# A change to a kernel

A Trainium2 kernel in raw Bass. Each change is traced through the code before it is run; then its result is given, and at the end why.

## The inputs

From the reference program:

~~~python
D_MODEL = 1024
BATCH = 1
SEQ = 512
DEPTH = 2
D_CONV = D_MODEL
CONV_WIDTH = 3
RET_HEADS = 4
RET_QK_DIM = 128
RET_V_DIM = 256
RET_QK = RET_HEADS * RET_QK_DIM
RET_V = RET_HEADS * RET_V_DIM
CHUNK = 128
ROPE_BASE = 10000.0
D_FF = 4 * D_MODEL
EPS = 1e-6
MAX_START = 1024
IN_SIZES = (D_CONV, D_CONV, D_CONV, RET_QK, RET_QK, RET_V, RET_V, D_MODEL, D_MODEL)
D_IN = 3 * D_CONV + 2 * RET_QK + 2 * RET_V + 2 * D_MODEL
DEPTH_2 = 1
GRID_W = 64
CTX_LEN = 256
N_MIXERS = 2
N_MOD = 6
NORM_EPS = 1e-6
NA_HEADS = 16
NA_HEAD_DIM = D_MODEL // NA_HEADS
NA_WIN_H = 8
NA_WIN_W = 16
HY_FILTER_WIDTH = 64
HY_EMB_DIM = 33
HY_BANDS = (HY_EMB_DIM - 1) // 2
HY_SHORT_WIDTH = 3
HY_DECAY_TARGET = 1e-2
HY_SHORT_DECAY_PCT = 0.3
HY_LONG_DECAY_PCT = 1.5
D_FF_2 = 2816
FFN_CONV_WIDTH = 3
_drawn_inputs = setup_inputs
def setup_inputs(seed=0):
    out = dict(first_inputs(seed))
    for name, value in second_inputs(seed + 1).items():
        if name != "x":
            out[name + "_2"] = value
    return out
def setup_inputs(seed=0):
    import zlib
    import numpy as np
    out = dict(_drawn_inputs(seed))
    spreads = {}
    factors = {'ret_norm': 6.576,
     'norm_final': 2.727,
     'l0_norm1_2': 7.842,
     'l0_na_q_gain_2': 8.0,
     'l0_na_k_gain_2': 8.0,
     'l0_na_rpb_2': 8.0,
     'l0_ffn_conv_b_2': 31.567,
     'l0_norm2_2': 8.0}
    for name, (base, spread) in spreads.items():
        noise = np.random.default_rng([zlib.crc32(name.encode()), seed]).standard_normal(out[name].shape)
        drawn = base * np.exp(spread * noise) if base else spread * noise
        out[name] = __import__('jax').numpy.asarray(drawn.astype(out[name].dtype))
    for name, factor in factors.items():
        out[name] = (out[name] * factor).astype(out[name].dtype)
    return out
~~~

## The kernel

This version passes the check below. Parts that the changes do not touch are left out, as marked.

~~~python
from contextlib import ExitStack
import numpy as np
import concourse.bass as bass
from concourse import mybir
F32 = mybir.dt.float32
F32R = mybir.dt.float32r
I32 = mybir.dt.int32
ACT = mybir.ActivationFunctionType
ALU = mybir.AluOpType
AX_X = mybir.AxisListType.X
P = 128
D = 1024
DT = D // P
S = 512
# ... lines 15 to 40 left out
JOB_FF = JOB_O + O_JOBS
FF_GROUP_JOBS = 2 * DT
LAYER_JOBS = JOB_FF + FF_GROUPS * FF_GROUP_JOBS
# ... lines 44 to 66 left out
NH, HD = 16, 64
# ... lines 68 to 89 left out
OWN_V = [[(VA, slice(0, 64)), (VC, slice(0, P))], [(VC, slice(0, P)), (VE, slice(64, P))]]
FAST = ((0, 1), (0, 2), (0, 3), (1, 1), (1, 2))
FAST_JOBS = {L * LAYER_JOBS + JOB_FF + g * FF_GROUP_JOBS + 2 * j: (L, g, j)
             for L, g in FAST for j in range(DT // 2)}
PAIR_OF = {n: i for i, n in enumerate(sorted(FAST_JOBS))}
# ... lines 95 to 97 left out
PIECES = ("A11", "S3", "S2", "S4", "A12", "S1", "A22")
PLACE = {"A11": 0, "S3": 1, "S2": 2, "S4": 3, "A12": 4, "S1": 6, "A22": 7}
# ... lines 100 to 144 left out
def build(nc, x, ctx_in, weights, mod_weights, params, positions, decay, key_mask, rpb, block_ones, ident, out):
# ... lines 146 to 149 left out
    with ctx:
# ... lines 151 to 244 left out
        ps = ctx.enter_context(nc.psum_tensor("ps", [P, 8, 512], F32))
# ... lines 246 to 252 left out
        SUM_OF_BANK = {"S3": 5, "S4": 5, "S2": 6, "S1": 6}
# ... lines 254 to 327 left out
        item_ready = {kind: sem(f"item_{kind}_ready") for kind in ("kc", "k", "q")}
        vt_ready = sem("vt_ready")
        v_mm = sem("v_mm")
        v_ready = sem("v_ready")
        bias_cleared = sem("bias_cleared")
        bias_ready = sem("bias_ready")
        s_ready = sem("s_ready")
        min_ready = sem("min_ready")
        exp_ready = sem("exp_ready")
        inv_ready = sem("inv_ready")
        prob_ready = sem("prob_ready")
        turned = sem("turned")
        pt_ready = sem("pt_ready")
        weighed = sem("weighed")
        o_split = sem("o_split")
        piece_summed = {piece: sem(f"{piece}_summed") for piece in ("S1", "S2", "S3", "S4")}
        piece_high = {piece: sem(f"{piece}_high") for piece in PIECES if piece != "A22"}
        piece_low = {piece: sem(f"{piece}_low") for piece in PIECES if piece != "A22"}
        piece_used = {piece: sem(f"{piece}_used") for piece in PIECES if piece != "S4"}
        first_copied = sem("first_copied")
        second_kept = sem("second_kept")
        third_kept = sem("third_kept")
        c22_added = sem("c22_added")
        c21_added = sem("c21_added")
        diff_ready = sem("diff_ready")
        diff_scaled = sem("diff_scaled")
        t_whole = sem("t_whole")
        t_high = sem("t_high")
        t_ready = sem("t_ready")
        e_squared = sem("e_squared")
        conv_ready = sem("conv_ready")
        out_stored = sem("out_stored")
        by_group = mod[:, :].rearrange("p (g s w) -> p g s w", s=MOD_GROUP, w=2)
        def vector(which, m=0, who=0):
            if who:
                return mod_ctx[:, (which * DT + m) * 2:(which * DT + m) * 2 + 1]
            at_tile = MOD_ORDER.index(which * DT + m)
            return mod[:, at_tile * 2:at_tile * 2 + 1]
        def all_of(which, who=0):
            if who:
                return mod_ctx[:, 2 * which * DT:2 * (which + 1) * DT].rearrange(
                    "p (g s w) -> p g s w", s=MOD_CTX, w=2)[:, :, :, 0]
            if which < 2:
                g = which * DT // MOD_CTX
                return by_group[:, g:g + DT // MOD_CTX, 0:MOD_CTX, 0]
            first = MOD_ORDER.index(which * DT)
            return mod[:, 2 * first:2 * (first + DT)].rearrange("p (g s w) -> p g s w", s=MOD_CTX, w=2)[:, :, :, 0]
        def by_tile(ap, first, count, offset=0):
            return ap[:, offset + 2 * first:offset + 2 * (first + count)].rearrange("p (s w) -> p s w", w=2)[:, :, 0]
        def by_column(ap):
            return ap.rearrange("p (r c) -> p c r", c=GRID_W)
        def g_kept(m):
            return early[:, m, :] if m < EARLY_G else Cf[:, m, :]
        def centered(tile):
            return Cf[:, 6 + tile % 2, :]
        def qk_place(job):
            return (job % 2) * RH + job // 2
        def v_columns(tile):
            return slice(tile // TOK * V_WIDE, (tile // TOK + 1) * V_WIDE)
        def in_columns(ap):
            return ap.rearrange("p (c r) -> p c r", r=GRID_H)
        def job_of(T, kind):
            return ATT_JOB + 3 * T + ("k", "q", "v").index(kind)
        def ctx_values(T):
            return ps[:, CTX_BANK, CTX:2 * CTX] if T else ps[:, OUT_BANK, 0:CTX]
        def ctx_sums(T):
            return ps[:, CTX_BANK, CTX:2 * CTX] if T else ps[:, SUM_BANK, 0:CTX]
        def place(piece, pair):
            return PLACE[piece] + (2 * (pair % 2) if piece == "S4" else 0)
        def raw_of(piece, n):
            block, half = {"A11": (0, 0), "A12": (0, 1), "A22": (1, 1)}[piece]
            return w_raw[:, (n + block) % RING, half * V_WIDE:(half + 1) * V_WIDE]
        def sum_place(piece, n):
            if FAST_JOBS[n][2] == 0 or piece == "S1":
                return set_lo_f[:, place(piece, PAIR_OF[n]), :]
            return ps[:, SUM_OF_BANK[piece], :]
        def halves(ap):
            return ap.rearrange("p (a n) -> p a n", n=HALF_T)
        def free_of(engine, piece, n):
            j, i = FAST_JOBS[n][2], PAIR_OF[n]
            if j == 0:
                engine.wait_ge(jobs_done, n + place(piece, i) // 2 + 1)
            elif piece == "S4":
                engine.wait_ge(jobs_done, n + 2)
            else:
                engine.wait_ge(piece_used[piece], i)
        def head_bias(head, kind):
            o = (head % BIAS_SLOTS) * BIAS_LEN + kind * KEYS
            own = bias[:, o:o + KEYS]
            return bass.AP(tensor=own.tensor, offset=own.offset,
                           ap=[list(own.ap[0]), [BIAS_SLOTS * BIAS_LEN - o, 2], [1, KEYS]])
        block = ctx.enter_context(nc.Block())
        @block.sync
        def _(sp):
            for j in range(X_PARTS):
                part, cols = slice(j * X_PART, (j + 1) * X_PART), slice(0, BLK)
                if j == 0:
                    sp.dma_start(X[:, 0, :], x[:, 0, :]).then_inc(first_tile_loaded, 16)
                    sp.dma_start(w_raw[:, 0, 0:V_WIDE], weights[0][:, 0:V_WIDE]).then_inc(first_weights_loaded, 16)
                    part, cols = slice(1, X_PART), slice(V_WIDE, BLK)
                sp.dma_start(X[:, part, :], x[:, part, :]).then_inc(x_loaded[j], 16)
                sp.dma_start(w_raw[:, j, cols], weights[j][:, cols]).then_inc(w_loaded[j], 16)
                if j == 1:
                    sp.dma_start(z_pos[:, :], positions).then_inc(positions_loaded, 16)
            def load_rounds(first, last):
                with sp.Fori(first, last) as i:
                    for q in range(RING):
                        sp.wait_ge(w_lo_ready, i * RING + (q - RING + 1))
                        sp.dma_start(w_raw[:, q, :], weights[i * RING + q]).then_inc(w_loaded[q], 16)
            def load(n):
                before = n - RING
                if before - before % 2 in PAIR_OF:
                    if before % 2 == 0:
                        sp.wait_ge(w_lo_ready, before + 2)
                        sp.wait_ge(piece_summed["S1"], PAIR_OF[before] + 1)
                else:
                    sp.wait_ge(w_lo_ready, before + 1)
                sp.dma_start(w_raw[:, n % RING, :], weights[n]).then_inc(w_loaded[n % RING], 16)
            sp.wait_ge(first_low, 2)
            done = 1
            for L, g in FAST:
                start = (L * LAYER_JOBS + JOB_FF + g * FF_GROUP_JOBS) // RING + 1
                if start > done:
                    load_rounds(done, start)
                for n in range(start * RING, start * RING + DT):
                    load(n)
                done = start + DT // RING
            load_rounds(done, ATT_ROUND)
            def load_reach(head):
                if head + 2 < NH:
                    sp.wait_ge(bias_ready, head + 1)
                    sp.dma_start(toeplitz[:, head % 2, :], rpb[head + 2]).then_inc(toep_loaded[head % 2], 16)
            for n in range(ATT_JOB, ATT_JOB + 2 * RING - 1):
                load(n)
            for T in range(TILES):
                n = ATT_JOB + 3 * T + 2 * RING - 1
                load(n)
                load_reach(2 * T)
                load(n + 1)
                load_reach(2 * T + 1)
                load(n + 2)
            load(WO_JOB + 2 * RING - 1)
            load_rounds(WO_ROUND + 2, ROUNDS)
            for m in range(DT):
                if m == DT - 1:
                    sp.wait_ge(last_half, 1)
                    sp.dma_start(out[:, m, 0:S // 2], X[:, m, 0:S // 2]).then_inc(out_stored, 16)
# ... lines 475 to 481 left out
        def _(pool):
            def low(n, q, hi=None, lo=None, first=False):
# ... lines 484 to 486 left out
                for c in range(V_WIDE if first else 0, BLK, LOW_COLS):
                    last = nc.gpsimd.tensor_tensor(lo[:, c:c + LOW_COLS], w_raw[:, q, c:c + LOW_COLS],
# ... lines 489 to 494 left out
            def piece_lows(piece, n):
# ... lines 496 to 498 left out
                if piece == "S2":
# ... lines 500 to 504 left out
                for c in range(0, V_WIDE, LOW_COLS):
                    last = nc.gpsimd.tensor_tensor(set_lo[:, s, c:c + LOW_COLS], whole[:, c:c + LOW_COLS],
# ... lines 507 to 513 left out
            for L in range(DEPTH):
# ... lines 515 to 525 left out
                for g in range(FF_GROUPS):
# ... lines 527 to 530 left out
                    for piece in ("A11", "S2", "A12", "S4", "A22"):
                        piece_lows(piece, n)
                    for j in range(DT // 2):
                        m = n + 2 * j
                        if j:
                            piece_lows("S1", m)
# ... lines 537 to 544 left out
            def head_biases(head):
# ... lines 546 to 551 left out
                for kind in range(3):
# ... lines 553 to 555 left out
                    last = nc.gpsimd.tensor_tensor(
# ... lines 557 to 576 left out
        def _(pe):
            def product(dst, w, xs, start, stop, joined=False):
                for a, (l, r) in enumerate(((0, 0), (0, 1), (1, 0))):
# ... lines 580 to 609 left out
            def fast_pair(n, part):
# ... lines 611 to 620 left out
                elif part == 7:
                    quarter("S3", n, c21, T(T3), start=True)
                elif part == 6:
                    pe.wait_ge(first_copied, i + 1)
                    quarter("S2", n, c12, T(T2))
# ... lines 626 to 628 left out
                elif part == 5:
                    pe.wait_ge(second_kept, i + 1)
                    quarter("S1", n, c12, T(T1))
# ... lines 632 to 637 left out
            def turn_mod(L, g):
# ... lines 639 to 645 left out
                for s, src in enumerate(summed):
# ... lines 647 to 771 left out
            for L in range(DEPTH):
# ... lines 773 to 791 left out
                for g in range(FF_GROUPS):
# ... lines 793 to 795 left out
                    if (L, g) in FAST:
# ... lines 797 to 799 left out
                        for j, m in enumerate(pairs):
# ... lines 801 to 845 left out
            def dense(T, kind, first, last):
                n = job_of(T, kind)
                if first == 0:
                    pe.wait_ge(w_lo_ready, n + 1)
                    if kind == "k" and T:
                        pe.wait_ge(sq_ready["q"], T)
                    if kind == "q" and T:
                        pe.wait_ge(vt_ready, 2 * T)
                    if kind == "v":
                        pe.wait_ge(sq_ready["k"], T + 1)
                for k in range(first, last):
                    if T == 0 and kind == "k":
                        pe.wait_ge(tiles_ready, ATT_TILE + (k + 1))
                    mm = product(ps[:, n % 2, :], weight_tiles(n, k), (H_hi[:, k, :], H_lo[:, k, :]),
                                 k == 0, k == DT - 1)
                if last == DT:
                    mm.then_inc(jobs_done, 1)
# ... lines 863 to 872 left out
                    pe.wait_ge(root_ready["kc"], T + 1)
                dst = ctx_values(T) if kind == "v" else ps[:, CTX_BANK, 0:CTX]
                for k in range(DT):
                    if T == 0 and kind == "k":
                        pe.wait_ge(hc_ready, k + 1)
                    mm = product(dst, weight_tiles(n, k), (HC_hi[:, k, :], HC_lo[:, k, :]), k == 0, k == DT - 1)
                mm.then_inc(ctx_mm, 1)
            def head_sums(T, kind):
                pe.wait_ge(sq_ready[kind], T + 1)
                if kind == "kc":
                    dst, src = ctx_sums(T), sq_kc
                    pe.wait_ge(vt_ready, 2 * T)
                elif kind == "k":
                    dst, src = ps[:, SUM_BANK, :], sq_k
                    pe.wait_ge(v_ready, 2 * T)
                    if T == 0:
                        pe.wait_ge(root_ready["kc"], 1)
                else:
                    dst, src = ps[:, SUM_BANK, :], sq_q
                    pe.wait_ge(root_ready["k"], T + 1)
                nc.tensor.matmul(dst, block_sb[:, :], src[:, :], start=True, stop=True).then_inc(sum_ready[kind], 1)
            def turn_values(T, part):
                if part == 0:
                    pe.wait_ge(vt_ready, 2 * T + 2)
                    pe.wait_ge(root_ready["q"], T + 1)
                else:
                    pe.wait_ge(v_ready, 2 * T + 1)
                for c, tile in enumerate(range(4) if part == 0 else range(4, 7)):
                    if tile < len(V_STARTS):
                        src = vt[:, V_STARTS[tile]:V_STARTS[tile] + P]
                    else:
                        src = vt_ctx[:, (tile - 5) * P:(tile - 4) * P]
                    mm = nc.tensor.transpose(ps[:, SUM_BANK, c * P:(c + 1) * P], src, ident_sb[:, :])
                mm.then_inc(v_mm, 1)
            def scores(g):
                T, i = divmod(g, STEPS)
                if i == 0:
                    for kind in ("k", "q", "kc"):
                        pe.wait_ge(item_ready[kind], T + 1)
                if g:
                    pe.wait_ge(min_ready, 2 * g)
                step = S - KEY0[i]
                first = (T % 2) * HEAD_KEYS + KEY0[i]
                for a, (l, r) in enumerate(((0, 0), (0, 1), (1, 0))):
                    for head in range(2):
                        rows = slice(HD * head, HD * head + HD)
                        mm = nc.tensor.matmul(
                            ps[:, SCORE_BANKS[head], :], (q_hi, q_lo)[l][rows, T % 2, i * P:(i + 1) * P],
                            (k_hi, k_lo)[r][rows, first:first + 2 * step].rearrange("p (a n) -> p a n", n=step)[:, :, 0:KEYS],
                            start=a == 0, stop=a == 2)
                        if a == 2:
                            mm.then_inc(s_ready, 1)
            def turn(g, head):
                pe.wait_ge(prob_ready, 2 * g + head + 1)
                if 2 * g + head:
                    pe.wait_ge(pt_ready, 2 * g + head)
                for c, at_col in enumerate(CHUNK_COLS[g % STEPS]):
                    mm = nc.tensor.transpose(ps[:, TURN_BANK, c * P:(c + 1) * P], prob[:, head, at_col:at_col + P],
                                             ident_sb[:, :])
                mm.then_inc(turned, 1)
            def weigh(T, side):
                pe.wait_ge(pt_ready, 2 * (STEPS * T + 2 * side + 2))
                if side == 0:
                    pe.wait_ge(v_ready, 2 * T + 2)
                    if T:
                        pe.wait_ge(o_split, T)
                o0 = side * 2 * P
                cols = [slice(HD * head, HD * head + HD) for head in range(2)]
                for c, tile in enumerate((VX0, VX1, SHARED_V[side])):
# ... lines 942 to 952 stand in the diff
                    pe.wait_ge(w_lo_ready, WO_JOB + m + 1)
                    if m == 0:
                        pe.wait_ge(sq_ready["q"], TILES)
                    else:
                        pe.wait_ge(vt_ready, 2 * TILES)
                    if m == 3:
                        pe.wait_ge(v_ready, 2 * TILES)
                for k in range(first, last):
                    pe.wait_ge(o_split, k + 1)
                    mm = product(ps[:, m, :], weight_tiles(WO_JOB + m, k), (B_hi[:, k, :], A_lo[:, k, :]),
                                 k == 0, k == DT - 1)
                if last == DT:
                    mm.then_inc(jobs_done, 1)
            def output_ahead(first, last):
                if first == 0:
                    pe.wait_ge(w_lo_ready, WO_JOB + WO_AHEAD + 1)
                    pe.wait_ge(min_ready, 2 * STEPS * TILES)
                for k in range(first, last):
                    pe.wait_ge(o_split, k + 1)
                    mm = product(ps[:, WO_BANK, :], (wo_hi[:, k * P:(k + 1) * P], wo_lo[:, k * P:(k + 1) * P]),
                                 (B_hi[:, k, :], A_lo[:, k, :]), k == 0, k == DT - 1)
                if last == DT:
                    mm.then_inc(jobs_done, 1)
            def up_shifts(n, k):
                for q in range(2):
                    for part, w in enumerate(weight_tiles(n + q, k)):
                        mm = nc.tensor.matmul(ps[:, SHIFT_BANK + q, 0:2], w, shift_parts[:, k, :],
                                              start=k == 0 and part == 0, stop=k == DT - 1 and part == 1)
                if k == DT - 1:
                    mm.then_inc(shift_mm, 1)
            def pair_job(n, q0, ready, counted, hi, lo):
                pe.wait_ge(w_lo_ready, n + q0 + 2)
                pe.wait_ge(bank_free, n + q0 + 2)
                for k in range(DT):
                    pe.wait_ge(ready, counted + k + 1)
                    for q in range(q0, q0 + 2):
                        mm = product(ps[:, q, :], weight_tiles(n + q, k), (hi[:, k, :], lo[:, k, :]),
                                     k == 0, k == DT - 1)
                        if k == DT - 1:
                            mm.then_inc(jobs_done, 1)
                    if q0 == 0 and k < DT - 1:
                        up_shifts(n, k if k < 6 else 6)
                        if k == 6:
                            up_shifts(n, 7)
                        if k == 1:
                            split_sum(2 * DEPTH + 1, wo_squared, DT)
            def split_sum(v, last, count):
                pe.wait_ge(ss_ready, v + 1)
                nc.tensor.matmul(ps[:, NORM_BANK, :], ones[:, :], E[:, SUMSQ, :], start=True, stop=False)
                pe.wait_ge(last, count)
                nc.tensor.matmul(ps[:, NORM_BANK, :], ones[:, :], E[:, 0, :], start=False,
                                 stop=True).then_inc(ms_ready, 1)
            dense_ctx(0, "k")
            pe.wait_ge(ctx_rt_ready, 1)
            split_sum(2 * DEPTH, sq_done, 2 * DEPTH * DT)
            pe.wait_ge(ss1_ready, 1)
            pe.wait_ge(mod_reduced, DEPTH * FF_GROUPS)
            nc.tensor.matmul(ps[:, TOKEN_BANK, :], ones[:, :], early[:, SUM1, :], start=True,
                             stop=True).then_inc(ms1_ready, 1)
            pe.wait_ge(late_loaded, 16 * LATE)
            dense_ctx(0, "v")
            head_sums(0, "kc")
            dense_ctx(1, "k")
            for k in range(DT):
                dense(0, "k", k, k + 1)
                dense(0, "q", k, k + 1)
            head_sums(0, "k")
            dense(0, "v", 0, DT)
            head_sums(0, "q")
            dense(1, "k", 0, DT)
            turn_values(0, 0)
            dense(1, "q", 0, 2)
            turn_values(0, 1)
            scores(0)
# ... lines 1027 to 1041 stand in the diff
                        if p == 2:
                            dense(after, "k", 2, 4)
                        if p == 3:
                            dense(after, "q", 0, 2)
                    if t == TILES - 2 and p == 2:
                        output(0, 0, 2)
                    if t == TILES - 2 and p == 3:
                        turn_values(T, 1)
                        output(1, 3, 4)
                    if t == TILES - 1 and p == 0:
                        output(2, 0, 2)
                    if t == TILES - 1 and p == 1:
                        output(3, 0, 2)
                    if t == TILES - 1 and p == 2:
                        output(3, 4, 6)
                    if t == TILES - 1 and p == 3:
                        output_ahead(0, 2)
                    turn(g, 1)
                    if g + 1 < TILES * STEPS:
                        scores(g + 1)
                    if t == TILES - 1 and p == 3:
                        output_ahead(2, 3)
                    if p % 2:
# ... lines 1065 to 1071 stand in the diff
                            dense(T, "v", 0, 3)
                            if t == 1:
                                head_sums(T, "q")
                        if p == 1:
                            dense(T, "v", 5, DT)
                        if p == 2:
                            turn_values(T, 0)
                    if after < TILES:
                        if p == 1:
                            dense(after, "k", 0, 2)
                        if p == 2:
                            dense_ctx(after, "k")
                            dense(after, "k", 4, 6)
                            turn_values(T, 1)
                            dense(after, "k", 6, DT)
                        if p == 3:
                            head_sums(after, "kc")
                            head_sums(after, "k")
                            dense(after, "q", 2, 5)
                    if t == TILES - 2 and p == 2:
                        output(0, 2, 6)
                        output(1, 0, 3)
                    if t == TILES - 2 and p == 3:
                        output(1, 4, 6)
                    if t == TILES - 1 and p == 0:
                        output(2, 2, 6)
                    if t == TILES - 1 and p == 1:
                        output(3, 2, 4)
                    if t == TILES - 1 and p == 2:
                        for m in range(WO_AHEAD):
                            output(m, 6, 7)
            output_ahead(3, 5)
            for m in range(WO_AHEAD):
                output(m, 7, DT)
            output_ahead(5, DT)
            pe.wait_ge(w_lo_ready, WO_JOB + WO_AHEAD + 2)
            pe.wait_ge(bank_free, WO_JOB + WO_AHEAD + 2)
            for k in range(DT):
                mm = product(ps[:, 1, :], (w5_hi[:, k * P:(k + 1) * P], w5_lo[:, k * P:(k + 1) * P]),
                             (B_hi[:, k, :], A_lo[:, k, :]), k == 0, k == DT - 1)
            mm.then_inc(jobs_done, 1)
            for m in range(WO_AHEAD + 2, DT):
                job(WO_JOB + m, m % RING, B_hi, A_lo, None)
            n, tile = FF2_ROUND * RING, ATT_TILE + 2 * DT
            for g, kt in enumerate(FF2_GROUPS):
                hi, lo = ((A_hi, A_lo), (B_hi, B_lo))[g % 2]
                if g == 0:
                    pe.wait_ge(w_lo_ready, n + 2)
                    pe.wait_ge(shift_split, 1)
                    pair_job(n, 0, wo_parts, 0, C_hi, C_lo)
                    pair_job(n, 2, tiles_ready, ATT_TILE + DT, H_hi, H_lo)
                    jobs(n + RING, 2 * kt - RING, H_hi, H_lo, None)
                else:
                    jobs(n, 2 * kt, H_hi, H_lo, None)
                jobs(n + 2 * kt, DT, hi, lo, tile, kt)
                n += 2 * kt + DT
                tile += kt
        @block.scalar
        def _(act):
            act.dma_start(par[:, :], params).then_inc(par_loaded, 16)
            act.wait_ge(ones_set, 1)
            nc.scalar.activation(warm[:, :], ones[:, 0:1], ACT.Copy)
            def ahead(r, q):
                s = (q + RING - 1) % RING
                m = r if q == 0 else r + 1
                if isinstance(m, int) and m >= ROUNDS:
                    return
                act.wait_ge(w_loaded[s], (m + 1) * 16)
                act.wait_ge(jobs_done, m * RING + (s + 1))
# ... lines 1141 to 1187 left out
            def piece_highs(piece, n):
# ... lines 1189 to 1195 left out
                else:
                    act.wait_ge(piece_summed[piece], i + 1)
                    if FAST_JOBS[n][2]:
# ... lines 1199 to 1209 left out
            def keep_second(n):
                i = PAIR_OF[n]
                act.wait_ge(piece_used["S2"], i + 1)
# ... lines 1213 to 1215 left out
            def keep_third(n):
                i = PAIR_OF[n]
                act.wait_ge(piece_used["S3"], i + 1)
# ... lines 1219 to 1221 left out
            def squares_of(n, t):
                i, m = PAIR_OF[n], 2 * FAST_JOBS[n][2] + t
# ... lines 1224 to 1226 left out
            def block_high(n, last_pair=None):
# ... lines 1228 to 1231 left out
                else:
                    act.wait_ge(piece_used["S3"], PAIR_OF[last_pair] + 1)
# ... lines 1234 to 1237 left out
            def fast_up(L, g, n0):
                for j in range(DT // 2):
# ... lines 1240 to 1242 left out
                    if j:
                        piece_highs("S1", n)
# ... lines 1245 to 1247 left out
                    if more:
                        piece_highs("S3", n + 2)
# ... lines 1250 to 1260 left out
                    if more:
                        piece_highs("S2", n + 2)
# ... lines 1263 to 1272 left out
            def down_high(n0, m, L, g):
                if m + 3 < DT:
                    block_high(n0 + m + 3)
                elif (L, g + 1) in FAST:
                    first = n0 + DT
                    for piece in (("A11", "S3"), ("S2", "S4"), ("A12",))[m - 5]:
                        piece_highs(piece, first)
                    if m == DT - 1:
                        piece_highs("S1", first)
# ... lines 1282 to 1440 left out
            for side in range(2):
                act.dma_start(toeplitz[:, side, :], rpb[side]).then_inc(toep_loaded[side], 16)
# ... lines 1443 to 1557 left out
            for g, kt in enumerate(FF2_GROUPS):
# ... lines 1559 to 1589 left out
        def _(dve):
# ... lines 1591 to 1624 left out
            def finish_last(m):
# ... lines 1626 to 1631 left out
                if m:
                    last = V.tensor_tensor(early[:, SUM1, :], early[:, SUM1, :], early[:, SQUARES1[m % 2], :], ALU.add)
# ... lines 1634 to 1717 left out
            for L in range(DEPTH):
# ... lines 1719 to 1862 left out
                    add_to_stream(r + (JOB_O + m) // RING, m // RING, m % RING)
                    if m:
                        finish_stream(2 * L + 1, m - 1, gain)
                finish_stream(2 * L + 1, DT - 1, gain).then_inc(ss_ready, 1)
                invert_root(2 * L + 1)
                def ctx_block(m):
                    V.scalar_tensor_tensor(out=HC_lo_f[:, m, :], in0=ctx_sb[:, m, :], scalar=gains[:, DT + m:DT + m + 1],
                                           in1=ctx_root[:, :], op0=ALU.mult, op1=ALU.mult).then_inc(hc_scaled, 1)
                    if m:
                        ctx_low(m - 1)
                def ctx_low(m):
                    dve.wait_ge(hc_high, m + 1)
                    V.scalar_tensor_tensor(out=HC_lo[:, m, :], in0=HC_lo_f[:, m, :], scalar=vector(SH1, m, 1),
                                           in1=HC_hi[:, m, :].bitcast(F32), op0=ALU.add,
                                           op1=ALU.subtract).then_inc(hc_ready, 1)
                def t_diffs():
                    V.tensor_tensor(T_lo_f[:, T1, :, :], X[:, 0:HALF_K, HALF_T:S], X[:, 0:HALF_K, 0:HALF_T],
                                    ALU.subtract).then_inc(diff_ready, 1)
                def t_sums(t):
                    dve.wait_ge(diff_scaled, 2 * L + (1 if t == T3 else 2))
                    fence()
                    half = slice(0, HALF_T) if t == T4 else slice(HALF_T, S)
                    for k in range(HALF_K):
                        last = V.scalar_tensor_tensor(out=T_lo_f[:, t, k, :], in0=X[:, HALF_K + k, half],
                                                      scalar=column(PAR_NORM2 + HALF_K + k, L),
                                                      in1=T_lo_f[:, {T3: T3, T2: T1, T4: T2}[t], k, :],
                                                      op0=ALU.mult, op1=ALU.subtract)
                    last.then_inc(t_whole, 1)
                def t_lows(t):
                    dve.wait_ge(t_high, 4 * L + (2, 3, 1, 4)[t])
                    V.tensor_tensor(T_lo[:, t, :, :], T_lo_f[:, t, :, :], T_hi[:, t, :, :].bitcast(F32),
                                    ALU.subtract).then_inc(t_ready, 1)
                def t_step(s):
                    if s == 0:
                        t_diffs()
                    elif s == 2:
                        t_sums(T3)
                    elif s == 4:
                        t_sums(T2)
                    elif s == 6:
                        t_sums(T4)
                def ff_up(rg, hi, lo, lo_f, context=False, opening=False):
                    with dve.Fori(0, 1 if context or opening else DT // RING) as i:
                        for s in range(DT if context or opening else RING):
                            if opening:
                                t_step(s)
                            q, m = s % RING, i * RING + s
                            if context and s == 2:
                                dve.wait_ge(ctx_squared, 1)
                                V.tensor_reduce(ctx_sum[:, :], ctx_sq[:, :, :].rearrange("p k t -> p t k"), AX_X,
                                                ALU.add).then_inc(ctx_ss_ready, 1)
                            if context and s == 5:
                                dve.wait_ge(ctx_rt_ready, 1)
                                V.reciprocal(ctx_root[:, :], ctx_root[:, :])
                                fence()
                            if context and s >= 6:
                                ctx_block(s - 6)
                            job_done(rg + i + s // RING, q)
                            V.tensor_tensor(E[:, q % 2, :], ps[:, q, :], rstd[:, :], ALU.mult).then_inc(bank_free, 1)
                            fence()
                            V.scalar_tensor_tensor(out=lo_f[:, m, :], in0=E[:, q % 2, :], scalar=0.0, in1=E[:, q % 2, :],
                                                   op0=ALU.max, op1=ALU.mult)
                            split(lo_f[:, m, :], hi[:, m, :], lo[:, m, :])
                def sum_of(piece, n):
                    i = PAIR_OF[n]
                    s = place(piece, i)
                    a11, a12 = (w_raw[:, n % RING, h * V_WIDE:(h + 1) * V_WIDE] for h in range(2))
                    a21, a22 = (w_raw[:, (n + 1) % RING, h * V_WIDE:(h + 1) * V_WIDE] for h in range(2))
                    if piece == "S3":
                        for b in range(n, n + 2):
                            dve.wait_ge(w_loaded[b % RING], (b // RING + 1) * 16)
                    fence()
                    if FAST_JOBS[n][2] == 0 or piece == "S1":
                        free_of(dve, piece, n)
                    a, b, op = {"S3": (a11, a21, ALU.subtract), "S2": (a22, sum_place("S3", n), ALU.subtract),
                                "S4": (a12, sum_place("S2", n), ALU.subtract),
                                "S1": (a21, a22, ALU.add)}[piece]
                    V.tensor_tensor(sum_place(piece, n), a, b, op).then_inc(piece_summed[piece], 1)
                def sum_low(piece, n):
                    i = PAIR_OF[n]
                    s = place(piece, i)
                    dve.wait_ge(piece_high[piece], i + 1)
                    V.tensor_tensor(set_lo[:, s, :], sum_place(piece, n), set_hi[:, s, :].bitcast(F32),
                                    ALU.subtract).then_inc(piece_low[piece], 1)
                def add_c22(n):
                    i = PAIR_OF[n]
                    dve.wait_ge(third_kept, i + 1)
                    dve.wait_ge(piece_used["S1"], i + 1)
                    V.tensor_tensor(second_out[:, HALF_T:S], ps[:, n % RING + 1, 0:HALF_T], kept[:, 1, :],
                                    ALU.add).then_inc(c22_added, 1)
                def second_of(n):
                    i = PAIR_OF[n]
                    dve.wait_ge(piece_used["A22"], i + 1)
                    V.tensor_tensor(second_out[:, 0:HALF_T], ps[:, THIRD_BANK[i % 2], 0:HALF_T], kept[:, 0, :],
                                    ALU.add).then_inc(c21_added, 1)
                    fence()
                    if i:
                        dve.wait_ge(e_squared, 2 * i - 1)
                    V.scalar_tensor_tensor(out=E[:, 1, :], in0=second_out[:, :], scalar=0.0, in1=rstd[:, :],
                                           op0=ALU.max, op1=ALU.mult).then_inc(bank_free, 1)
                def first_of(n):
                    q = n % RING
                    dve.wait_ge(jobs_done, n + 2 + RING)
                    if PAIR_OF[n]:
                        dve.wait_ge(e_squared, 2 * PAIR_OF[n])
                    V.scalar_tensor_tensor(out=halves(E[:, 0, :]), in0=ps[:, q:q + 2, 0:HALF_T],
                                           scalar=0.0, in1=halves(rstd[:, :]), op0=ALU.max,
                                           op1=ALU.mult).then_inc(bank_free, 1)
                def fast_low(n, t):
                    m = 2 * FAST_JOBS[n][2] + t
                    dve.wait_ge(e_squared, 2 * PAIR_OF[n] + 2 - t)
                    V.tensor_tensor(A_lo[:, m, :], Alf[:, m, :], A_hi[:, m, :].bitcast(F32),
                                    ALU.subtract).then_inc(tiles_ready, 1)
                def fast_up(n0):
                    for j in range(DT // 2):
                        n = n0 + 2 * j
                        more = j + 1 < DT // 2
                        if j:
                            add_c22(n - 2)
                            sum_of("S1", n)
                        if more:
                            sum_of("S3", n + 2)
# ... lines 1985 to 1992 stand in the diff
                            first_of(n - 2)
                            fast_low(n - 2, 1)
                            fast_low(n - 2, 0)
                        if more:
                            sum_low("S4", n + 2)
                    last = n0 + DT - 2
                    add_c22(last)
                    second_of(last)
                    first_of(last)
                    fast_low(last, 1)
                    fast_low(last, 0)
                def first_pair(n, m):
                    if m == 4:
                        sum_of("S3", n)
                    elif m == 5:
                        sum_of("S2", n)
                        sum_of("S4", n)
                        sum_low("S3", n)
                    elif m == 7:
                        sum_of("S1", n)
                        sum_low("S1", n)
                def mod_step(g, k):
                    if k == 0:
                        dve.wait_ge(mod_loaded, (L * FF_GROUPS + g + 1) * 16)
                    sums = [(0, MOD_GROUP, mod_w[:, :, 0:P])]
                    if L == 0:
                        sums.insert(0, (1, MOD_CTX, ctx_acc[:, :, :]))
                    for who, tiles, acc in sums:
                        if k == 0:
                            step = V.tensor_scalar(acc, mod_w[:, 0:tiles, 0:P], cond[:, 0, who:who + 1], None, ALU.mult)
                            fence()
                        else:
                            step = V.scalar_tensor_tensor(out=acc, in0=mod_w[:, 0:tiles, k * P:(k + 1) * P],
                                                          scalar=cond[:, k, who:who + 1], in1=acc,
                                                          op0=ALU.mult, op1=ALU.add)
                    return step
                def mod_reduce(g):
                    dve.wait_ge(mod_used, L * FF_GROUPS + g + 2)
                    first = (L * FF_GROUPS + g) * MOD_GROUP
                    reduced = V.tensor_reduce(by_tile(mod, first, MOD_GROUP), mod_turns[:, 0:MOD_GROUP, :], AX_X, ALU.add)
                    if L == 0:
                        reduced = V.tensor_reduce(by_tile(mod_ctx, g * MOD_CTX, MOD_CTX),
                                                  mod_turns[:, MOD_GROUP:MOD_GROUP + MOD_CTX, :], AX_X, ALU.add)
                    reduced.then_inc(mod_reduced, 1)
                def ff_down(rg, g):
                    last_group = g == FF_GROUPS - 1
                    gain = lambda m: column(PAR_NORM1 + m, L + 1)
                    for m in range(DT):
                        for k in mod_steps(L, g)[m]:
                            step = mod_step(g, k)
                            if k == DT - 1:
                                step.then_inc(mod_summed, 1)
                            else:
                                fence()
                        if m == mod_turn(L, g) + 1:
                            mod_reduce(g)
                        add_to_stream(rg + m // RING, m // RING, m % RING)
                        if g == 0 and 0 < m < 5:
                            t_lows((T3, T1, T2, T4)[m - 1])
                        if (L, g + 1) in FAST:
                            first_pair((rg + DT // RING) * RING, m)
                        if not last_group:
                            fence()
                        elif L == DEPTH - 1:
                            if m < 6:
                                ctx_block(2 + m)
                            if m == 6:
                                ctx_low(DT - 1)
                            if m:
# ... lines 2062 to 2232 left out
            def wo_part(m):
# ... lines 2234 to 2239 left out
                if 0 < m < DT - 1:
                    last = V.tensor_tensor(E[:, SUMSQ, :], E[:, SUMSQ, :], E[:, SQUARES[m % 2], :], ALU.add)
# ... lines 2242 to 2265 left out
            for g, kt in enumerate(FF2_GROUPS):
# ... lines 2267 to 2323 left out
    both = lambda *parts: np.stack(parts, 1).reshape(-1, P, D)
# ... lines 2325 to 2409 left out
~~~

## The check

Each version is built for the chip and then run in the instruction-level simulator with its race detector on. The run must end, and the outputs must be finite and agree with the reference within bounds. A version can fail by a data race, a semaphore race, a deadlock, NaN or inf, wrong values, a read of memory that it has not written, or a refusal by the build. The simulator fills memory that was never written with NaN and refuses most reads of bytes that still belong to an earlier tile.

## Change 1, to the kernel above

~~~diff
--- before.py
+++ after.py
@@ -942,11 +942,12 @@
                     for head in range(2):
                         nc.tensor.matmul(ps[cols[head], OUT_BANK, o0:o0 + 2 * P], v_sb[:, T % 2, tile, cols[head]],
                                          pt[:, head, c, :, :].rearrange("p t n -> p (t n)"), start=c == 0, stop=False)
-                for t, (tile, rows) in enumerate(OWN_V[side]):
+                for a, t in enumerate((1, 0) if side == 0 else (0, 1)):
+                    tile, rows = OWN_V[side][t]
                     for head in range(2):
                         mm = nc.tensor.matmul(ps[cols[head], OUT_BANK, o0 + t * P:o0 + (t + 1) * P],
                                               v_sb[rows, T % 2, tile, cols[head]], pt[rows, head, 3, t, :],
-                                              start=False, stop=t == 1)
+                                              start=False, stop=a == 1)
                 mm.then_inc(weighed, 1)
             def output(m, first, last):
                 if first == 0:
@@ -1027,15 +1028,17 @@
             dense(1, "q", 2, 3)
             head_sums(1, "kc")
             head_sums(1, "k")
-            dense(1, "q", 3, 5)
+            dense(1, "q", 3, 7)
             for t in range(TILES):
                 T, after = t + 1, t + 2
                 for p in range(STEPS):
                     g = STEPS * t + p
                     turn(g, 0)
                     if T < TILES:
-                        if p == 0:
+                        if p == 0 and t:
                             dense(T, "q", 5, 7)
+                        if p == 0 and t == 0:
+                            dense(T, "q", 7, DT)
                         if p == 1:
                             dense(T, "v", 3, 5)
                     if after < TILES:
@@ -1065,7 +1068,8 @@
                         weigh(t, p // 2)
                     if T < TILES:
                         if p == 0:
-                            dense(T, "q", 7, DT)
+                            if t:
+                                dense(T, "q", 7, DT)
                             dense_ctx(T, "v")
                             if t != 1:
                                 head_sums(T, "q")
@@ -1985,8 +1989,8 @@
                         if j:
                             second_of(n - 2)
                         if more:
+                            sum_of("S2", n + 2)
                             sum_low("S3", n + 2)
-                            sum_of("S2", n + 2)
                             sum_low("S2", n + 2)
                             sum_of("S4", n + 2)
                         if j:
~~~

### Trace

1. Hunks in order.
 - Hunk 1, `weigh`: at side 0 the two own-tile products run t=1 then t=0, and `stop` moves to the second one; `OUT_BANK`, `v_sb`, `pt`, `weighed`.
 - Hunk 2, PE: `dense(1, "q", 3, 7)` replaces `3, 5` before the loop; at t=0, p=0 the early slot runs `7, DT`; `jobs_done`, bank n % 2.
 - Hunk 3, PE: the later `dense(T, "q", 7, DT)` is skipped at t=0.
 - Hunk 4, DVE `fast_up`: `sum_of("S2", n + 2)` now precedes `sum_low("S3", n + 2)`; PSUM banks 5 and 6, `piece_summed`, `piece_high`, `piece_low`.

2. Hunk 1, operands. `OWN_V[0]` is `[(VA, 0:64), (VC, 0:P)]`. Side 0 now issues a=0: t=1, tile VC, all rows, columns o0+128..o0+255; then a=1: t=0, tile VA, rows 0:64, columns o0..o0+127. Each t keeps its own tile, rows, `pt` slice and columns. Side 1 gives (0, 1), so `a == t` and nothing changes there.

3. Do accumulation or completion break? The c=0 matmul starts all 256 columns for each head's 64 partitions, c=1 and c=2 add to them, and both own products use `start=False`, so swapping two adds to disjoint columns leaves the sums alone. The Trainium skill's PSUM page says `last_mm` has no observable effect. `mm.then_inc(weighed, 1)` now rides a 64-row matmul at side 0, as it already does at side 1 (rows 64:P); the TensorE page states that matmuls finish in program order, so the count still covers every product before it.

4. Hunks 2 and 3, coverage. For T=1: 0..2, 2..3, 3..7 before the loop, then 7..8 at t=0, p=0. Each k runs once, with start at k=0 and stop and `jobs_done` at k=7. At t=1, T=2: 0..2 and 2..5 come from the previous trip's p=3, then 5..7 and 7..8 follow with `if t` true. At the last t, `T < TILES` is false and nothing runs.

5. Does earlier completion reorder or block anything? Segments with `first` above 0 hold no wait when T=1, so no new blocking point arises on PE. `jobs_done` still rises in the order k1, q1, v1, because `dense(1, "v", 0, 3)` stands later. `turn` and `scores` use other banks by name. At t=0, `head_sums(1, "q")` still waits on `sq_ready["q"]` ≥ 2. The consumer of q1 stands in lines left out, but the printed indices send T=1 to slot `T % 2` = 1, while `scores(1)` reads slot 0. No fault shows here.

6. Hunk 4, values. Take j=0, so n+2 has `FAST_JOBS[..][2]` = 1. `sum_place("S3")` is `ps[:, 5, :]` and `sum_place("S2")` is `ps[:, 6, :]`. DVE writes bank 5 with `sum_of("S3")`, incrementing `piece_summed["S3"]`. Then `sum_of("S2")` calls `fence()`, skips `free_of` since j is not 0, reads `a22` and bank 5, and writes bank 6. S3 is written before it is read, one PSUM input is used, and bank 5 is overwritten by S4 only after `sum_low("S3")`. Values stay right.

7. Is bank 6 free for the earlier write? Its former pair's S2 was read by ACT before that pair's `sum_low("S2")`, which waited on `piece_high["S2"]`; the DVE readers precede it, with the `fence()` of `sum_of` between. That part closes for j ≥ 1.

8. Who else touches bank 5 meanwhile? ACT's `piece_highs("S3", n + 2)` waits `piece_summed["S3"]` ≥ i+1 and makes the high part of the sum, from which `sum_low` subtracts `set_hi`; its copy line is left out, but its source must be that sum, in bank 5. Formerly DVE ran `dve.wait_ge(piece_high["S3"], i + 1)` inside `sum_low("S3")` before `sum_of("S2")` read bank 5. That wait now follows the read. After `piece_summed["S3"]`, DVE's S2 read and ACT's read of the same bank and all quadrants have nothing between them. `second_of` between them, at j>0, waits only on `piece_used["A22"]` and `e_squared` for the former pair.

9. Is read against read harmless? The PSUM page says no: ScalarE and VectorE reading one bank and quadrant at once raise `PSUM_COLLISION` and give wrong data. `first_pair` may delay `sum_low("S3")` because its j=0 sums live in `set_lo_f`, which is SBUF. S4 after `sum_low("S2")` keeps the guarded order for bank 6.

10. No cycle appears: ACT needs only `piece_summed["S3"]`, given before S2, and `piece_low["S3"]` merely comes later. Hunks 1 to 3 look sound. The expected first failure is an unordered ScalarE and VectorE access to PSUM bank 5 in the first fast group, for j = 1 to 3. The remaining doubt is ACT's unprinted wait, and whether the two reads meet or are reported.

Verdict before the run: it fails with a data race (chance of passing: 20 in 100).

### Result

The version failed with a data race.

~~~text
PsumBankConflict: PSUM bank conflict (core 0): Activation READ(ps) and the earlier DVE READ(ps) both use PSUM bank 5, partitions 0-31, and nothing orders them: the earlier instruction is DVE instruction #446 and engine Activation is only synchronized with DVE instructions through #445.
Prior Instruction I-16412 : DVE TensorTensor out=[dt.float32@ps_set+3072:[[4096, 128], [1, 512]]] in=[dt.float32@w_raw_66_set+3584:[[4096, 128], [1, 512]], dt.float32@ps_set+2560:[[4096, 128], [1, 512]]] op=AluOpType.subtract  update:S[S2_summed]++1
Current Instruction I-13031 : ACT Activation wait:S[S3_used]>=1 out=[dt.float32r@set_hi_86_set+512:[[4096, 128], [1, 512]]] in=[dt.float32@ps_set+2560:[[4096, 128], [1, 512]], 0, 1, 0] func=ActivationFunctionType.Copy  update:S[S3_high]++1
~~~

## Trying a fix

Step 8 found it: DVE #446, the S2 subtract, reads bank 5 (`ps_set+2560`) while Activation's S3 copy, synchronized only through #445, reads it too. S2 needs `piece_high["S3"]` first; waiting there keeps hunk 4's order. `first_pair` keeps its sums in SBUF.

~~~diff
--- before.py
+++ after.py
@@ -1990,4 +1990,5 @@
                             second_of(n - 2)
                         if more:
+                            dve.wait_ge(piece_high["S3"], PAIR_OF[n + 2] + 1)
                             sum_of("S2", n + 2)
                             sum_low("S3", n + 2)
~~~

The wait puts ACT's S3 read before DVE's S2 read of bank 5, as the original `sum_low("S3")` did. No increment is added, and the repeated wait is already satisfied. DVE blocks where it formerly blocked, so no new cycle is expected; S4 still follows both lows. The remaining risk is a fault in hunks 1 to 3 that the first one hid, chiefly the earlier end of the q job. Chance of passing: 88 in 100.

The patched version passed the check.

The run confirms that the added wait clears the conflict and that the version passes; no chip ran it. The patch cures the fault and keeps S2 ahead of the S3 low in `fast_up`. It gives up the overlap of DVE's S2 subtract with ACT's S3 copy, which cannot be allowed while S3 lies in bank 5. Hunks 1 to 3 passed with it, but no run tested them alone.

## Why change 1 failed

The deciding rule is on the Trainium skill's PSUM page: two engines that access one bank and quadrant at the same time collide, read against read included. Before the change, the `dve.wait_ge(piece_high[piece], i + 1)` inside `sum_low` kept the two reads apart. A chip would be harmed whenever the reads overlap: `PSUM_COLLISION` and wrong read data. That overlap was not run on a chip.

The trace in hindsight. Step 8 decided it, and step 9 supplied the rule for two reads.

One clause of step 10 is false: ACT does not need only `piece_summed["S3"]`, since I-13031 also waits for `S3_used>=1`. The conclusion that no cycle appears stands: the patched version keeps the moved order, and its run ended.

Step 8 rested on the left-out ACT copy line; I-13031 confirms its source. The result settles step 10's doubt about the unprinted ACT wait, which orders nothing against the S2 subtract, and shows that the checker reports read against read.

Step 7's argument covers pairs whose predecessor used bank 6; the loop trip `j` = 0 was left open there. Step 5's q1 consumer lies in left-out lines. The patched version keeps all four hunks, and the check found no fault in hunks 1 to 3.

To carry over. When a read of a PSUM bank is moved ahead of a wait on another engine's completion, check whether that wait also kept the other engine's access to the same bank and quadrant apart, since even two reads, one by ScalarE and one by VectorE, collide there when they overlap.
